# A change to a kernel

A Trainium2 kernel in raw Bass for eight cores. Each change is traced through the code before it is run; then its result is given, and at the end why.

## The inputs

From the reference program:

~~~python
D_MODEL = 1024
BATCH = 1
SEQ = 256
DEPTH = 1
DEC_BATCH = 1
DEC_SEQ = 1024
PAST_LEN = 256
GRID_W = 64
N_MOD = 6
RET_HEADS = 8
RET_DK = 64
RET_DV = 64
RET_WIDTH = RET_HEADS * RET_DV
RET_QK_WIDTH = RET_HEADS * RET_DK
RET_CHUNK = 128
RWKV_HEADS = 8
RWKV_HD = 64
RWKV_WIDTH = RWKV_HEADS * RWKV_HD
LORA_W = 64
LORA_A = 64
LORA_G = 128
CONV_W = 3
PEER_HEADS = 8
N_KEYS = 128
N_EXPERTS = N_KEYS * N_KEYS
PEER_DQ = 256
PEER_TOPK = 16
PEER_BLOCK = 128
ROPE_BASE = 10000.0
NORM_EPS = 1e-6
GN_EPS = 64e-5
IN_SIZES = (RET_QK_WIDTH, RET_QK_WIDTH, RET_WIDTH, RET_WIDTH,
            RWKV_WIDTH, RWKV_WIDTH, RWKV_WIDTH, LORA_W, LORA_A, LORA_G,
            D_MODEL, D_MODEL)
IN_COLS = sum(IN_SIZES)
IN_SPLITS = tuple(sum(IN_SIZES[:i + 1]) for i in range(len(IN_SIZES) - 1))
kernel_name = 'hybrid_retention_rwkv7_peer_diffusion_step'
~~~

The reference program's inputs, by name, type and shape, before any split over the cores:

~~~text
x_prompt: float32 [1, 256, 1024]
x_sample: float32 [1, 1024, 1024]
state_ret: float32 [1, 1, 2, 8, 64, 64]
state_rwkv: float32 [1, 1, 2, 8, 64, 64]
c: float32 [1, 1024]
c_ctx: float32 [1024]
ada_w: float32 [1, 1024, 6144]
ada_b: float32 [1, 6144]
norm1_g: float32 [1, 1024]
w_in: float32 [1, 1024, 5888]
ret_decay: float32 [1, 2, 8]
ret_gn_w: float32 [1, 512]
ret_gn_b: float32 [1, 512]
rwkv_conv: float32 [1, 3, 1536]
rwkv_w0: float32 [1, 2, 512]
rwkv_w2: float32 [1, 2, 64, 512]
rwkv_a0: float32 [1, 2, 512]
rwkv_a2: float32 [1, 2, 64, 512]
rwkv_g2: float32 [1, 128, 512]
rwkv_k_k: float32 [1, 512]
rwkv_k_a: float32 [1, 512]
rwkv_r_k: float32 [1, 8, 64]
rwkv_gn_w: float32 [1, 512]
rwkv_gn_b: float32 [1, 512]
w_br_a: float32 [1, 512, 1024]
w_br_b: float32 [1, 512, 1024]
w_out: float32 [1, 1024, 1024]
norm2_g: float32 [1, 1024]
peer_wq: float32 [1, 1024, 2048]
peer_keys: float32 [1, 8, 2, 128, 128]
peer_u: float32 [1, 16384, 1024]
peer_v: float32 [1, 16384, 1024]
final_norm_g: float32 [1024]
~~~

## The kernel

This version passes the check below. Parts that the changes do not touch are left out, as marked.

~~~python
import math
from contextlib import ExitStack
import numpy as np
import concourse.bass as bass
from concourse import mybir
from concourse.alu_op_type import AluOpType as ALU
ACT = mybir.ActivationFunctionType
AX = mybir.AxisListType
F32 = mybir.dt.float32
F32R = mybir.dt.float32r
U32 = mybir.dt.uint32
P = 128
# ... lines 13 to 16 left out
H, HD = 8, 64
PAIRS = H // 2
MODS = 6
CH = 64
OWN_CH = 3
OWN = OWN_CH * CH
SLOTS = T_LAT // CH - OWN_CH + 1
FOR = SLOTS * CH
OWN_W = OWN + 2
EDGES = OWN_W + FOR
TX = EDGES + 2 * SLOTS
# ... lines 28 to 30 left out
TM = OWN // 2
FT = (SLOTS + 1) // 2
LATENT_STARTS = [0, 171, 342, 512, 684, 832]
CTX_STARTS = [0, 64]
PT = 2 * math.ceil(T_LAT / len(LATENT_STARTS) / 2)
SHIFT = OWN - PT
TP = PT // 2
NORM_EPS, GN_EPS = 1e-6, 64e-5
DECAY = math.exp(-0.5)
BASE = 8
LEVELS = [8, 16, 32]
NL = len(LEVELS)
# ... lines 43 to 49 stand in the diff
BATCH = 32
QKV_N = 256
QKV = 6
N_KEYS = 128
TOPK = 16
LANES = [slice(0, HD), slice(HD, P)]
LANE = 2 * TOPK
TOK = P // LANE
GROUP = BATCH // TOK
def linker(eng, sem):
    count = [0]
    def link(ins, behind=0):
        count[0] += 1
        ins.then_inc(sem, 1)
        if count[0] > behind:
            eng.wait_ge(sem, count[0] - behind)
    return link
# ... lines 67 to 73 left out
    def sb(name, shape, dt=F32):
        return ctx.enter_context(nc.sbuf_tensor(name, shape, dt))
    def pb(name, shape, dt=F32):
        return ctx.enter_context(nc.psum_tensor(name, shape, dt))
    def sem(name):
        taken.append(nc.alloc_semaphore(name))
        return taken[-1]
# ... lines 81 to 100 left out
        mm = nc.tensor.matmul(out, a, b, start=start and n == 0, stop=stop and n == len(passes) - 1)
    return mm
def entry_and_wide(nc, d, g, hh, hl, h_own, w, out, raw, first, lent, rs, sq):
# ... lines 104 to 111 left out
    with ExitStack() as ctx:
        sb, pb, sem = opener(nc, ctx)
# ... lines 114 to 117 left out
        cT, sig = sb("en_cT", [P, KD]), sb("en_sig", [P, KD])
        mean, eps = sb("en_mean", [P, P]), sb("en_eps", [P, 1])
        inside = sb("wp_inside", [P, TX])
        wh, wl = ([sb(f"wp_w{q}{u}", [P, KD, P], F32R) for u in range(2)] for q in "hl")
        ps = [[pb(f"wp_ps{u}{n}", [P, 512]) for n in range(3)] for u in range(2)]
        cols, late = pb("en_cols", [P, 2 * KD]), pb("md_cols", [P, (MODS - 2) * KD])
        qkv = raw[:].rearrange("p (k n) -> p k n", k=KD)
        in_c, in_small, c_s, const_s, sq_s, sum_s, root_s, scaled_s, hi_s, full_s, low_s = (
            sem("en_" + n) for n in ("in_c", "in_small", "c", "const", "sq", "sum", "root", "scaled", "hi", "full", "low"))
        pe_sum_s, dve_sum_s, pool_sum_s, turned_s, mod_s, link_s, linkp_s = (
            sem("en_" + n) for n in ("pe_sum", "dve_sum", "pool_sum", "turned", "mod", "link", "linkp"))
        w_hi, w_lo, mm_done, copied, in_s, late_s, late_mod_s = (
            sem("wp_" + n) for n in ("whi", "wlo", "mm", "cp", "in", "late", "late_mod"))
# ... lines 131 to 152 left out
        with nc.Block() as block:
# ... lines 154 to 278 left out
            def _(dve):
# ... lines 280 to 329 left out
                V.tensor_tensor(first[1][:], qkv, first[0][:], ALU.subtract).then_inc(q_lo, 1)
                dve.wait_ge(late_s, PAIRS_OF)
                at = slice(2 * KD, MODS * KD)
                V.tensor_tensor(g["mod"][:, at], late[:], g["bias"][:, at], ALU.add).then_inc(late_mod_s, 1)
# ... lines 334 to 346 stand in the diff
        tiles = [(b, o, t) for b in range(QKV) for o, n in ((True, 2), (False, FT if b < 4 else 0)) for t in range(n)]
        last_of = {b: max(n for n, x in enumerate(tiles) if x[0] == b) for b in range(QKV)}
        def rows(o, t):
            return TM if o else (P if 2 * t + 2 <= SLOTS else CH)
# ... lines 351 to 356 stand in the diff
            @block.tensor
            def _(pe):
                for n, (b, o, t) in enumerate(tiles):
                    if b and tiles[n - 1][0] != b:
                        pe.wait_ge(w_lo, b)
                    if n >= NP:
                        pe.wait_ge(copied[n % 2], (n - NP) // 2 + 1)
# ... lines 364 to 368 left out
                    mm.then_inc(mm_done, 1)
# ... lines 370 to 374 left out
            def _(act):
                def split(b):
                    if b >= 2:
# ... lines 378 to 388 stand in the diff
            @block.vector
            def _(dve):
# ... lines 391 to 396 stand in the diff
                for n in range(1, len(tiles) + 1, 2):
                    if n < len(tiles):
# ... lines 399 to 443 stand in the diff
        ident = sb("r_ident", [P, P])
        pkv = [pb(f"r_pkv{r}", [P, PAIRS, P]) for r in range(2)]
        shared = [pb(f"r_shared{u}", [P, 512]) for u in range(2)]
# ... lines 447 to 486 stand in the diff
                sp.wait_ge(fin_s, 2)
                sp.dma_start(state_out, fin[:]).then_inc(states_stored, 16)
                sp.wait_ge(states_stored, 16)
            @block.scalar
            def _(act):
# ... lines 492 to 509 stand in the diff
                for r in range(2):
                    for j in range(PAIRS):
                        A(qd[:, r, j, :], pos[:, r, :], ACT.Exp, scale=lgp[:, r, j:j + 1]).then_inc(tab_s, 1)
                def decays(h):
                    act.wait_ge(in_l, 16 * len(late))
                    if h >= 2:
                        act.wait_ge(mask_u, h - 1)
                    for r in range(2):
                        A(mt[h % 2][:, r, :, :], diff[:, r, :, :], ACT.Exp, scale=lgr[0:TM, r, h:h + 1]).then_inc(mask_e, 1)
# ... lines 519 to 534 stand in the diff
                A(oT[:], po[:, :, 0:OWN], ACT.Copy).then_inc(tcp_s, 1)
            @block.tensor
            def _(pe):
                MM = nc.tensor.matmul
                for step, n in order:
                    if step == "narrow":
                        pe.wait_ge(in_w[n % NW], 16 * (n // NW + 1))
                        if n >= 2:
                            pe.wait_ge(copied, n - 1)
# ... lines 544 to 546 left out
                    if step == "turn":
                        if n == 0:
                            pe.wait_ge(in_c, 16 * len(consts))
                            pe.wait_ge(orot_s, 1)
                        t, a = divmod(n, 2)
                        if n >= 2:
                            pe.wait_ge(tcp_s, n - 1)
                        for j in range(PAIRS):
                            mm = nc.tensor.transpose(ptr[n % 2][:, j, :], rot[:, 2 * t + a, j * P:(j + 1) * P], ident[0:TM, 0:TM])
                        mm.then_inc(tr_s, 1)
                    if step == "foreign":
# ... lines 558 to 564 stand in the diff
                        e, j = n % 2, n // 2
                        pe.wait_ge(tcp_s, 4)
                        if n >= 2:
                            pe.wait_ge(pm_s, n - 1)
# ... lines 569 to 571 left out
                        mm.then_inc(sc_s, 1)
# ... lines 573 to 584 left out
                    if step == "last":
                        pe.wait_ge(ok_s, 1)
                        pe.wait_ge(edge_s, 1)
                        for r in range(2):
                            for j in range(PAIRS):
                                for t in range(2):
                                    mm = MM(pkv[r][:, j, :], ok[:, r, t, j * P:(j + 1) * P],
                                            own[:, t, 512 + j * P:512 + (j + 1) * P], start=(t == 0), stop=(t == 1))
                        mm.then_inc(kvo_s, 1)
            @block.vector
            def _(dve):
# ... lines 596 to 671 stand in the diff
                for r, part in ((0, FW), (1, BW)):
                    for e in range(2):
                        ins = TT(edge[LANES[e], part, :], edge[LANES[e], part, :], pkv[r][LANES[e], :, LANES[e]], ALU.add)
                ins.then_inc(edge_s, 1)
                for r in range(2):
                    ins = TT(ok[:, r].rearrange("p t (h c) -> p t h c", h=H),
# ... lines 678 to 690 stand in the diff
                           owd[:].unsqueeze(3).broadcast_to([P, 2, PAIRS, HD]), ALU.mult).then_inc(fin_s, 1)
                    if h + 4 < H:
                        dve.wait_ge(pm_s, h + 1)
                        mask_of(h + 4)
                dve.wait_ge(kvo_s, 1)
                dve.wait_ge(fin_s, 1)
# ... lines 697 to 699 left out
                ins.then_inc(fin_s, 1)
# ... lines 701 to 704 left out
NORM_CONSTANTS = {"c_blk": [P, P], "gn_wb": [P, 2, 2, PAIRS], "c_place": [P, 2]}
def foreign_operands(nc, d, shared, wide, fx, fv, fg, h_own, narrow, ahead):
    CUT = 8 * CH
# ... lines 708 to 717 stand in the diff
        lora, eps = sb("fo_lora", [P, FOR]), sb("fo_eps", [P, 1])
        blk, cols, tap, bias = (shared[n] for n in ("c_blk", "rw_cols", "rw_ftap", "rw_fbias"))
        reset, real = sb("fo_reset", [P, FOR]), sb("fo_real", [P, FOR])
# ... lines 721 to 728 left out
        ps = [pb(f"nf_ps{u}", [P, OWN_W]) for u in range(2)]
        (next_s, init_s, lora_s, zw_s, za_s, sw_s, a_s, sqr_s, n2_s, norm_s, u_s, e_s, done_s, link_s) = (
            sem("fo_" + x) for x in ("next", "init", "lora", "zw", "za", "sw", "a", "sqr", "n2", "norm", "u", "e", "done", "link"))
        kc_s, kept_s, kmid_s, vmid_s, reset_s, real_s, inw_s = (
            sem("fo_" + x) for x in ("kc", "kept", "kmid", "vmid", "reset", "real", "inw"))
        mm_done, copied = sem("nf_mm"), sem("nf_cp")
# ... lines 735 to 737 left out
        edge = lambda n, side: wide[:, n, EDGES + side * SLOTS:EDGES + (side + 1) * SLOTS].unsqueeze(2)
# ... lines 739 to 858 left out
                def values(j):
                    link(conv(fv[:, j, :], WV + j, j, 1, vmid_s))
                    dve.wait_ge(real_s, 16)
                    link(TT(fv[:, j, :], fv[:, j, :], real[:], ALU.mult))
                def decays(j):
                    u = j % 2
                    dve.wait_ge(sw_s, j + 1)
                    dve.wait_ge(reset_s, 16)
                    link(V.tensor_tensor_scan(cum[u][:], reset[:], sw[u][:], 0.0, ALU.mult, ALU.add))
                    c3 = slots(cum[u][:])
                    link(V.tensor_scalar(small[:], c3[:, :, CH - 1], -0.5, None, ALU.mult))
                    link(TT(c3, c3, over(small[:], [P, SLOTS, CH]), ALU.add))
                    TT(u2[u][:], cum[u][:], sw[u][:], ALU.subtract).then_inc(u_s, 1)
# ... lines 872 to 900 left out
        for at, src in side:
            ins = eng.tensor_tensor(tmp[:, :, at], src, tap[:, :, at], ALU.mult)
        link(ins)
        ins = eng.tensor_tensor(out, out, tmp, ALU.add)
# ... lines 905 to 907 left out
def own_operands(nc, shared, wide, narrow, ox, ov, og, bonus, ahead):
    with ExitStack() as ctx:
        sb, pb, sem = opener(nc, ctx)
        lora, eps, omka = sb("oo_lora", [P, OWN]), sb("oo_eps", [P, 1]), sb("oo_omka", [P, PAIRS])
        blk, cols, wa, reset = (shared[n] for n in ("c_blk", "rw_cols", "rw_wa", "c_oreset"))
        shape = [P, PAIRS, OWN]
# ... lines 914 to 926 stand in the diff
                              [(slice(0, OWN), x[:, :, 2:2 + OWN])], [col(3 * q + t) for t in range(3)])
        with nc.Block() as block:
            @block.sync
# ... lines 930 to 932 left out
            def _(pool):
                link = linker(pool, linkp_s)
                conv(nc.gpsimd, link, rc[:], tv[:], narrow[:, WR:WR + PAIRS, :], 0).then_inc(rc_s, 1)
# ... lines 936 to 938 left out
            def _(act):
# ... lines 940 to 943 left out
                def gates(r):
# ... lines 945 to 956 left out
                for r in range(2):
                    act.wait_ge(u_s, r + 1)
                    last = cum[:].rearrange("p j (c t) -> p j c t", t=CH)[:, :, :, CH - 1]
                    A(og[:, :, r, :], last, ACT.Exp, scale=-DECAY).then_inc(e_s, 1)
                    if r == 0:
                        act.wait_ge(bon_s, 1)
                    A(eR[:], (cum, u2)[r][:], ACT.Exp, scale=(-DECAY, DECAY)[r]).then_inc(e_s, 1)
                    act.wait_ge(e_s, 4 * r + 2)
                    A(u2[:], u2[:], ACT.Exp, scale=-DECAY).then_inc(e_s, 1)
                    A(cum[:], cum[:], ACT.Exp, scale=DECAY).then_inc(e_s, 1)
# ... lines 967 to 974 stand in the diff
                pe.wait_ge(lora_s, 2)
                def gates(r):
# ... lines 977 to 994 left out
            def _(dve):
# ... lines 996 to 1005 left out
                flat = lambda t: t[:].rearrange("p j t -> p (j t)")
                for r in range(2):
# ... lines 1008 to 1026 left out
                    TT(ox[:, :, r, QK, :], kd[:], eN[:], ALU.mult).then_inc(done_s, 1)
                    dve.wait_ge(done_s, r + 1)
                    if r == 0:
# ... lines 1030 to 1035 stand in the diff
        ("c_own_block", [P, CH // BASE]),
        ("c_blocks", [P, P]),
        ("c_mar", [P, 2, 2 * CH]),
# ... lines 1039 to 1045 left out
def rwkv(nc, constants, fx, fv, fg, ox, ov, og, yT, state_out, states_stored):
    U = 2 * PAIRS
    shape = [P, PAIRS, HD]
# ... lines 1049 to 1056 left out
    def prepare(g):
# ... lines 1058 to 1061 left out
        if groups[g][0] == "foreign":
            first = [[job("BA")], [("compact", g), job("KA")], [job("TV")]]
        else:
            first = [[job("BA0"), job("BA1")], [("compact", g), job("KA0")], [job("KA1"), job("TV")]]
        return first[0:2] + [first[2] + [job("low")], solve[0:2] + [job("TB")], solve[2:] + [job("TK")], []]
    carries = lambda i: [("carry", i, part) for part in ("X", "U", "S")] + ([("carry", i, "Y")] if i >= SLOTS else [])
    steps = sum(prepare(0), [])
    early = [("prepare", 1, name) for name in ("BA", "KA")]
    for step, row in zip(early, (4, BASE - 1)):
# ... lines 1071 to 1077 left out
        ahead = [[step for step in gap if step not in early] for gap in prepare(g + 1)]
# ... lines 1079 to 1087 left out
        sb, pb, sem = opener(nc, ctx)
        own_row, own_block, blocks, mar, lev, first, keep, cap, none, init, ident = constants.values()
# ... lines 1090 to 1101 left out
        edge, fin = sb("rw_edge", [P, U, HD]), sb("rw_fin", [P, U, HD])
        part, begin2 = fin[:].rearrange("p (r j) c -> p r j c", r=2), fin[:, 0:PAIRS, :]
# ... lines 1104 to 1107 left out
        pxu, ps = pb("rw_pxu", [P, U, CH]), pb("rw_ps", [P, U, CH])
# ... lines 1109 to 1486 left out
    shape = [P, PAIRS, OWN]
    with ExitStack() as ctx:
        sb, pb, sem = opener(nc, ctx)
# ... lines 1490 to 1493 left out
        ps = [pb(f"gn_ps{u}", [P, PAIRS, 256]) for u in range(2)]
        pg = pb("gn_pg", [P, PAIRS, 256])
        in_s, next_s, eps_s, sum_s, dev_s, sq_s, var_s, root_s, gate_s, out_s, link_s, linkp_s = (
            sem("gn_" + x) for x in ("in", "next", "eps", "sum", "dev", "sq", "var", "root", "gate", "out", "link", "linkp"))
# ... lines 1498 to 1559 left out
        sb, pb, sem = opener(nc, ctx)
        merged, t1 = sb("mg_m", [P, KD, PT]), [sb(f"mg_t{u}", [P, 2, OWN]) for u in range(2)]
        ps = [pb(f"mg_ps{u}", [P, 2, OWN]) for u in range(2)]
        po = [pb(f"mg_po{u}", [P, PT]) for u in range(2)]
# ... lines 1564 to 1567 left out
        in_x, mm_s, t_s, m_s, omm_s, out_s, next_s, link_s = (
            sem("mg_" + x) for x in ("in_x", "mm", "t", "m", "omm", "out", "next", "link"))
# ... lines 1570 to 1660 left out
def peer(nc, d, constants, w, g, h2, x1, store, stored):
# ... lines 1662 to 1665 left out
    CHUNKS = -(-TP // TOK)
    TPX = CHUNKS * TOK
# ... lines 1668 to 1673 left out
    rows = lambda n: LANE * min(TOK, TP - n % CHUNKS * TOK)
# ... lines 1675 to 1679 left out
        sb, pb, sem = opener(nc, ctx)
        keys, iota, ident, diag = constants.values()
        qT = [sb(f"ps_qT{u}", [P, PT]) for u in range(2)]
        sc = sb("ps_sc", [TP, H, 2, 2, N_KEYS])
# ... lines 1684 to 1687 left out
        top, pos = sb("ps_top", [TP, 2, TOPK]), sb("ps_pos", [TP, 2, TOPK], U32)
# ... lines 1689 to 1699 left out
        lane, mask = sb("pe_lane", [P, TOK]), sb("pe_mask", [P, GROUP, BATCH])
# ... lines 1701 to 1705 left out
        one = sb("pe_one", [TP, TPX, LANE], F32R)
# ... lines 1707 to 1721 left out
        flat = lambda x: x[:].rearrange("p h c a b -> p (h c a) b")
# ... lines 1723 to 2043 left out
def program(nc, d, out):
    blocks = lambda tensors, name: [(t[:], d[name][n]) for n, t in enumerate(tensors)]
    load = lambda tensors: [(t[:], d[name]) for name, t in tensors.items()]
    with ExitStack() as left:
        sb = lambda ctx, name, shape, dt=F32, side="left": ctx.enter_context(nc.sbuf_tensor(name, shape, dt, side=side))
        states_stored, y_stored = (nc.alloc_semaphore(n) for n in ("states_stored", "y_stored"))
# ... lines 2050 to 2053 left out
        g["one"] = sb(left, "one", [P, 1])
        h_own = sb(left, "h_own", [P, KD, OWN_W])
        x1 = h_own[:, :, 0:PT]
        with ExitStack() as mixers:
            pairs = lambda name: sb(mixers, name, [P, PAIRS, OWN])
            oT, bonus = pairs("oT"), pairs("bonus")
            fg, og = sb(mixers, "fg", [P, PAIRS, SLOTS]), sb(mixers, "og", [P, PAIRS, 2, OWN_CH])
            projected = ExitStack()
            with projected:
                normed, tokens = ExitStack(), ExitStack()
                side = lambda ctx, name, shape, dt=F32: sb(ctx, name, shape, dt, "right")
                hh = side(normed, "h_hi", [P, KD, TX], F32R)
                with ExitStack() as ctx:
                    lent = [side(ctx, f"md_lent{u}", [P, KD, ADA_N]) for u in range(4)]
                hl = side(normed, "h_lo", [P, KD, TX], F32R)
                raw = side(normed, "raw", [P, KD * QKV_N])
                with ExitStack() as ctx:
                    rs, sq = side(ctx, "en_rs", [P, TX]), [side(ctx, f"en_sq{u}", [P, TX]) for u in range(2)]
                pre = [side(normed, n, [P, KD, QKV_N], F32R) for n in ("qp_first_h", "qp_first_l")]
                first = ExitStack()
                ww = [side(first, f"wp_w{u}", [P, KD, P]) for u in range(2)]
# ... lines 2075 to 2089 stand in the diff
                foreign_operands(nc, d, {**shared, **foreign}, wide, fx, fv, fg, h_own, narrow, load(window))
                ox, ov = right(operands)("ox", [P, PAIRS, 2, 4, OWN]), right(operands)("ov", [P, PAIRS, OWN])
                constants = scan_constants(right(operands))
                own_operands(nc, {**shared, **foreign, **window}, wide, narrow, ox, ov, og, bonus, load(constants))
# ... lines 2094 to 2104 left out
def chunk_masks():
    s, t = np.arange(CH)[:, None], np.arange(CH)[None, :]
    before = [s < t, s > t]
# ... lines 2108 to 2110 left out
    both = lambda m: np.ascontiguousarray(np.tile(m, (2,) + (1,) * (m.ndim - 1)).astype(np.float32))
    return {"c_mar": both(mar), "c_lev": both(lev)}
def rope(tokens, latent):
# ... lines 2114 to 2117 left out
    cos = np.repeat(np.cos(ang)[:, :, None, :], 2, axis=2).reshape(-1, HD)
# ... lines 2119 to 2123 left out
    before, after = start, seq - start - OWN
# ... lines 2125 to 2135 left out
    rows = lambda w, n: np.ascontiguousarray(w.reshape(KD, P, n, -1).transpose(2, 1, 0, 3))
# ... lines 2137 to 2178 left out
    own = np.arange(start - 1, start + OWN + 1)
# ... lines 2180 to 2183 left out
    dist, here = np.zeros((2, FT * P), np.float32), np.zeros((2, FT * P), np.float32)
    tok = np.zeros(FT * P, np.int64)
    for s, (r, tokens, real) in enumerate(slots):
        at = slice(s * CH, (s + 1) * CH)
# ... lines 2188 to 2191 left out
    foreign = np.concatenate([inside(t) for _, t, _ in slots])
    sums_on = foreign * np.concatenate([[0], foreign[:-1]]) * (np.arange(FOR) % CH != 0)
    tiles = lambda v: np.ascontiguousarray(v.reshape(2, FT, P).transpose(2, 0, 1))
    scale = np.float32(HD ** -0.5)
    fcos, fsin = rope(tok, latent)
# ... lines 2197 to 2199 left out
    first, keep, cap, none = np.zeros((2, SLOTS)), np.ones(SLOTS), np.zeros((2, SLOTS)), np.ones(2)
# ... lines 2201 to 2217 left out
        "c_fdist": tiles(dist), "c_fhere": tiles(here), "c_steps": everywhere([start, seq - start - OWN]),
# ... lines 2219 to 2229 left out
    shared = shared_inputs(a)
# ... lines 2231 to 2240 left out
        latent, _, _, given, _ = plan(c)
        y[latent][given:given + PT] = r[c]["out_y"].reshape(PT, D)
    heads = lambda s: s.reshape(2, HD, 2, PAIRS, HD).transpose(2, 3, 0, 1, 4).reshape(2, H, HD, HD)
    ends = lambda n: np.stack([heads(r[CORES - 1][n])[0], heads(r[CORES - len(CTX_STARTS)][n])[1]])
    full = lambda s: np.ascontiguousarray(s)[None, None]
    return (y[False][None], y[True][None], full(ends("out_ret")), full(ends("out_rwkv").transpose(0, 1, 3, 2)))
~~~

## The check

Each version is built for the chip and then run in the instruction-level simulator with its race detector on. The run must end, and the outputs must be finite and agree with the reference within bounds. A version can fail by a data race, a semaphore race, a deadlock, NaN or inf, wrong values, a read of memory that it has not written, or a refusal by the build. The simulator fills memory that was never written with NaN and refuses most reads of bytes that still belong to an earlier tile.

## Change 1, to the kernel above

~~~diff
--- before.py
+++ after.py
@@ -43,7 +43,7 @@
 QA, QR, QB, QK = range(4)
 FA, FB, FK = range(3)
 WR, RG, DG, GA, GB, NARROW = 0, 4, 8, 9, 17, 25
-EARLY = RG + PAIRS
+EARLY = WR + PAIRS
 WK, WV, DWDA, WIDE = 0, 4, 8, 9
 ADA_N = 256
 MERGE_NW, PEER_NW = 3, 3
@@ -334,13 +334,22 @@
                 dve.wait_ge(late_mod_s, 1)
                 V.scalar_tensor_tensor(g["gain2"][:], g["mod"][:, 4 * KD:5 * KD], 1.0, g["n2g"][:], ALU.add, ALU.mult)\
                     .then_inc(late_mod_s, 1)
-def qkv_projection(nc, hh, hl, weights, raw, first, own, fkv):
+def decay_tables(sb):
+    return {name: sb("r_" + name, shape) for name, shape in (
+        ("lgp", [P, 2, PAIRS]), ("lgr", [P, 2, H]), ("dist", [P, 2, FT]), ("here", [P, 2, FT]), ("tmp", [P, 4, 16]),
+        ("fdec", [P, 2, FT, H]), ("tail", [TM, 2, 2]), ("odec", [TM, 2, 2, H]))}
+def qkv_projection(nc, d, decay, hh, hl, weights, raw, first, own, fkv):
     NP = 4
     with ExitStack() as ctx:
         sb, pb, sem = opener(nc, ctx)
         w = raw[:].rearrange("p (k n) -> p k n", k=KD)
         wh, wl = ([half, sb(f"qp_w{x}", [P, KD, QKV_N], F32R)] for x, half in zip("hl", first))
         ps = [pb(f"qp_ps{u}", [P, QKV_N]) for u in range(NP)]
+        lgp, lgr, dist, here, tmp, fdec, tail, odec = decay.values()
+        fcos, fsin = sb("qp_fcos", [P, FT, HD]), sb("qp_fsin", [P, FT, HD // 2])
+        turn1, turn2 = (sb(f"qp_turn{u}", [P, QKV_N]) for u in range(2))
+        in_d, in_f, abs_s, one_s, log_s, arg_s, exp_s, dec_s, link_s, linka_s, keys_s = (
+            sem("qp_" + x) for x in ("in_d", "in_f", "abs", "one", "log", "arg", "exp", "dec", "link", "linka", "keys"))
         w_hi, w_lo, mm_done, zeroed = (sem("qp_" + x) for x in ("whi", "wlo", "mm", "zeroed"))
         copied = [sem(f"qp_cp{u}") for u in range(2)]
         in_w = sem("qp_in_w")
@@ -351,6 +360,10 @@
         with nc.Block() as block:
             @block.sync
             def _(sp):
+                for t, name in ((lgp, "decay_part"), (lgr, "decay_row"), (dist, "c_fdist"), (here, "c_fhere"), (tail, "c_tail")):
+                    sp.dma_start(t[:], d[name]).then_inc(in_d, 16)
+                for t, name in ((fcos, "c_fcos"), (fsin, "c_fsin")):
+                    sp.dma_start(t[:], d[name]).then_inc(in_f, 16)
                 for b in range(2, QKV):
                     sp.wait_ge(w_lo, b - 1)
                     sp.dma_start(w, weights[b]).then_inc(in_w, 16)
@@ -378,11 +391,30 @@
                         act.wait_ge(in_w, 16 * (b - 1))
                         act.wait_ge(mm_done, last_of[b - 2] + 1)
                     nc.scalar.activation(wh[b % 2][:], w, ACT.Copy).then_inc(w_hi, 1)
+                A = nc.scalar.activation
+                link = linker(act, linka_s)
+                def logs(step):
+                    if step == 0:
+                        act.wait_ge(in_d, 80)
+                        A(tmp[:, 0, 0:8], lgp[:].rearrange("p a b -> p (a b)"), ACT.Abs)
+                        link(A(tmp[:, 1, :], lgr[:].rearrange("p a b -> p (a b)"), ACT.Abs))
+                        A(tmp[:, 2, 0:8], tmp[:, 0, 0:8], ACT.Exp, scale=-1.0)
+                        A(tmp[:, 3, :], tmp[:, 1, :], ACT.Exp, scale=-1.0).then_inc(abs_s, 1)
+                    if step == 1:
+                        act.wait_ge(one_s, 2)
+                        A(tmp[:, 2, 0:8], tmp[:, 2, 0:8], ACT.Ln)
+                        A(tmp[:, 3, :], tmp[:, 3, :], ACT.Ln).then_inc(log_s, 1)
+                    if step == 2:
+                        act.wait_ge(arg_s, 1)
+                        A(odec[:], odec[:], ACT.Exp)
+                        A(fdec[:], fdec[:], ACT.Exp).then_inc(exp_s, 1)
                 split(1)
                 for n in range(0, len(tiles), 2):
                     act.wait_ge(mm_done, n + 1)
                     out, x = copy_out(n)
                     nc.scalar.activation(out, x, ACT.Copy).then_inc(copied[0], 1)
+                    if n < 6:
+                        logs(n // 2)
                     for b in range(2, QKV):
                         if n <= last_of[b - 2] < n + 2:
                             split(b)
@@ -391,6 +423,44 @@
                 def split(b):
                     dve.wait_ge(w_hi, b)
                     nc.vector.tensor_tensor(wl[b % 2][:], w, wh[b % 2][:], ALU.subtract).then_inc(w_lo, 1)
+                V = nc.vector
+                TT = V.tensor_tensor
+                link = linker(dve, link_s)
+                def logs(step):
+                    if step == 0:
+                        dve.wait_ge(abs_s, 1)
+                        V.tensor_scalar(tmp[:, 2, 0:8], tmp[:, 2, 0:8], 1.0, None, ALU.add).then_inc(one_s, 1)
+                        V.tensor_scalar(tmp[:, 3, :], tmp[:, 3, :], 1.0, None, ALU.add).then_inc(one_s, 1)
+                    if step == 1:
+                        dve.wait_ge(log_s, 1)
+                        for lg, q, n in ((lgp, 2, 8), (lgr, 3, 16)):
+                            v = lg[:].rearrange("p a b -> p (a b)")
+                            link(V.scalar_tensor_tensor(v, v, 0.0, tmp[:, q, 0:n], ALU.min, ALU.subtract))
+                        for r in range(2):
+                            ins = TT(fdec[:, r], dist[:, r, :].unsqueeze(2).broadcast_to([P, FT, H]),
+                                     lgr[:, r, :].unsqueeze(1).broadcast_to([P, FT, H]), ALU.mult)
+                            ins = TT(odec[:, r], tail[:, r, :].unsqueeze(2).broadcast_to([TM, 2, H]),
+                                     lgr[0:TM, r, :].unsqueeze(1).broadcast_to([TM, 2, H]), ALU.mult)
+                        ins.then_inc(arg_s, 1)
+                    if step == 2:
+                        dve.wait_ge(exp_s, 1)
+                        TT(fdec[:], fdec[:], here[:].unsqueeze(3).broadcast_to([P, 2, FT, H]), ALU.mult).then_inc(dec_s, 1)
+                def turn_keys(t):
+                    if t == 0:
+                        dve.wait_ge(in_f, 32)
+                        dve.wait_ge(copied[0], last_of[1] // 2 + 1)
+                        dve.wait_ge(copied[1], (last_of[1] + 1) // 2)
+                    x = fkv[:, t, 0:2 * QKV_N]
+                    v = x.rearrange("p (h s j f) -> p h s j f", h=H, s=2, j=2)
+                    heads = x.rearrange("p (h c) -> p h c", h=H)
+                    sine = fsin[:, t, :].rearrange("p (s f) -> p s f", s=2).unsqueeze(1).broadcast_to([P, H, 2, 16])
+                    each = lambda t: t[:].rearrange("p (h s f) -> p h s f", h=H, s=2)
+                    TT(each(turn1), v[:, :, :, 0, :], sine, ALU.mult)
+                    link(TT(each(turn2), v[:, :, :, 1, :], sine, ALU.mult))
+                    link(TT(heads, heads, fcos[:, t, :].unsqueeze(1).broadcast_to([P, H, HD]), ALU.mult))
+                    TT(v[:, :, :, 0, :], v[:, :, :, 0, :], each(turn2), ALU.subtract).then_inc(keys_s, 1)
+                    TT(v[:, :, :, 1, :], v[:, :, :, 1, :], each(turn1), ALU.add).then_inc(keys_s, 1)
+                    dve.wait_ge(keys_s, 2 * t + 2)
                 if SLOTS % 2:
                     nc.vector.memset(fkv[CH:P, FT - 1, :], 0.0).then_inc(zeroed, 1)
                 split(1)
@@ -399,45 +469,41 @@
                         dve.wait_ge(mm_done, n + 1)
                         out, x = copy_out(n)
                         nc.vector.tensor_copy(out, x).then_inc(copied[1], 1)
+                    if n < 6:
+                        logs(n // 2)
+                    t = (n - last_of[1]) // 2 - 1
+                    if 0 <= t < FT:
+                        turn_keys(t)
                     for b in range(2, QKV):
                         if n - 1 <= last_of[b - 2] < n + 1:
                             split(b)
-def retention(nc, d, own, fkv, oT, h_own, narrow, state_out, states_stored, ahead):
+def retention(nc, d, decay, own, fkv, oT, h_own, narrow, state_out, states_stored, ahead):
     NW = 3
     LAST_AT = 4
-    order, blocks = [], iter([("narrow", n) for n in range(EARLY)])
-    for n, before in enumerate((4, 1, 1, 1)):
-        order += [next(blocks) for _ in range(before)] + [("turn", n)]
-    order += list(blocks) + [("foreign", 0), ("foreign", 1), ("score", 0)]
+    order = [("foreign", 0), ("foreign", 1), ("narrow", 0), ("turn", 0), ("narrow", 1), ("turn", 1), ("narrow", 2), ("turn", 2),
+             ("turn", 3), ("narrow", 3), ("score", 0)]
     for h in range(H):
         order += [("score", h + 1)] * (h + 1 < H) + [("sum", h)] + [("last", 0)] * (h == LAST_AT)
     QS, KS = slice(1024, 1536), slice(0, 512)
     with ExitStack() as ctx:
         sb, pb, sem = opener(nc, ctx)
-        lgp, lgr = sb("r_lgp", [P, 2, PAIRS]), sb("r_lgr", [P, 2, H])
-        tmp = sb("r_tmp", [P, 4, 16])
-        dist = sb("r_dist", [P, 2, FT])
-        here = sb("r_here", [P, 2, FT])
+        lgp, lgr, fdec, odec = (decay[n] for n in ("lgp", "lgr", "fdec", "odec"))
         steps = sb("r_steps", [P, 2])
         pos = sb("r_pos", [P, 2, OWN])
         diff = sb("r_diff", [TM, 4, 2, OWN])
-        tail = sb("r_tail", [TM, 2, 2])
         cos, sin = sb("r_cos", [TM, 2, 2, HD]), sb("r_sin", [TM, 2, 2, HD // 2])
-        fcos, fsin = sb("r_fcos", [P, FT, HD]), sb("r_fsin", [P, FT, HD // 2])
-        fdec = sb("r_fdec", [P, 2, FT, H])
-        odec = sb("r_odec", [TM, 2, 2, H])
         r0 = sb("r_r0", [P, 2 * PAIRS, HD])
         r0d, owd = sb("r_r0d", [P, 2, PAIRS]), sb("r_owd", [P, 2, PAIRS])
         qd = sb("r_qd", [P, 2, PAIRS, OWN])
         mt = [sb(f"r_mt{u}", [TM, 2, 2, OWN]) for u in range(2)]
-        fx, fk = sb("r_fx", [P, FT, 512]), sb("r_fk", [P, FT, 512])
+        mask = [sb(f"r_mask{u}", [TM, 2, OWN]) for u in range(4)]
+        fk = [sb(f"r_fk{u}", [P, FT, 512]) for u in range(2)]
         rot = sb("r_rot", [TM, 4, 512])
         flat = lambda t: t[:].rearrange("p t c -> p (t c)")
-        ft1, ft2 = (flat(fk)[:, q * FT * 256:(q + 1) * FT * 256].rearrange("p (t c) -> p t c", t=FT) for q in range(2))
-        t1, t2 = (flat(fk)[0:TM, q * 1024:(q + 1) * 1024].rearrange("p (t c) -> p t c", t=4) for q in range(2))
-        xc = fx[0:TM, 0:4, :]
-        ok = flat(fk)[0:TM, 0:2048].rearrange("p (r t c) -> p r t c", r=2, t=2)
+        ok = flat(fk[0])[0:TM, 0:2048].rearrange("p (r t c) -> p r t c", r=2, t=2)
         qkT = sb("r_qkT", [P, 2, PAIRS, OWN])
+        spare = qkT[0:TM].rearrange("p a j t -> p (a j t)")
+        t1, t2 = ([spare[:, (2 * u + q) * 256:(2 * u + q + 1) * 256].unsqueeze(1) for u in range(2)] for q in range(2))
         qs = qd
         edge, fin = sb("r_edge", [P, 2 * PAIRS, HD]), sb("r_fin", [P, 2 * PAIRS, HD])
         pm = [sb(f"r_pm{u}", [TM, 2, OWN]) for u in range(2)]
@@ -447,40 +513,30 @@
         ptr = [b[:, 0:PAIRS * TM].rearrange("p (j t) -> p j t", j=PAIRS) for b in shared]
         psc = [b[0:TM, 0:2 * OWN].rearrange("p (t i) -> p t i", t=2) for b in shared]
         w = [sb(f"np_w{u}", [P, KD, P]) for u in range(NW)]
-        sig = sb("np_sig", [P, PAIRS, OWN_W])
-        spare = sig[0:TM].rearrange("p j t -> p (j t)")
-        both = lambda t: t.rearrange("p (t i) -> p t i", t=2)
-        mask = [sb(f"r_mask{u}", [TM, 2, OWN])[:] for u in range(2)] + [both(spare[:, u * 2 * OWN:(u + 1) * 2 * OWN]) for u in range(2)]
         ps = [pb(f"np_ps{u}", [P, OWN_W]) for u in range(2)]
-        mm_done, copied, sig_done, silu_s, masked_s = (sem("np_" + x) for x in ("mm", "cp", "sig", "silu", "masked"))
+        mm_done, copied, masked_s = (sem("np_" + x) for x in ("mm", "cp", "masked"))
         in_w = [sem(f"np_in_w{u}") for u in range(NW)]
         next_s = sem("r_next")
         om = sb("h_om", [P, 2])
         po = pb("r_po", [P, PAIRS, 256])
-        (in_c, in_e, in_f, in_l, abs_s, dec_s, lg_s, tab_s, mask_e, mask_u, link_s, fk_s, kvf_s, orot_s, tr_s, tcp_s, ok_s,
-         kvo_s, edge_s, qs_s, sc_s, pm_s, po_s, fin_s, arg_s) = (sem("r_" + n) for n in (
-             "in_c", "in_e", "in_f", "in_l", "abs", "dec", "lg", "tab", "mask_e", "mask_u", "link", "fk", "kvf", "orot", "tr", "tcp",
-             "ok", "kvo", "edge", "qs", "sc", "pm", "po", "fin", "arg"))
+        (in_c, in_e, in_l, tab_s, mask_e, mask_u, link_s, fk_s, kvf_s, orot_s, tr_s, tcp_s, ok_s,
+         kvo_s, edge_s, qs_s, sc_s, pm_s, po_s, fin_s) = (sem("r_" + n) for n in (
+             "in_c", "in_e", "in_l", "tab", "mask_e", "mask_u", "link", "fk", "kvf", "orot", "tr", "tcp",
+             "ok", "kvo", "edge", "qs", "sc", "pm", "po", "fin"))
         FW, BW = slice(0, PAIRS), slice(PAIRS, 2 * PAIRS)
         early = ((cos, "c_cos"), (sin, "c_sin"))
-        turns = ((fcos, "c_fcos"), (fsin, "c_fsin"))
-        consts = ((lgp, "decay_part"), (lgr, "decay_row"), (dist, "c_fdist"), (here, "c_fhere"), (steps, "c_steps"),
-                  (pos, "c_pos"), (tail, "c_tail"), (ident, "c_ident"))
+        consts = ((steps, "c_steps"), (pos, "c_pos"), (ident, "c_ident"))
         late = ((diff, "c_diff"), (r0, "ret_state"), (om, "c_ohalo"))
-        LATE_AT = 4
         with nc.Block() as block:
             @block.sync
             def _(sp):
                 for t, name in early:
                     sp.dma_start(t[:], d[name]).then_inc(in_e, 16)
-                for t, name in turns:
-                    sp.dma_start(t[:], d[name]).then_inc(in_f, 16)
+                for t, name in late:
+                    sp.dma_start(t[:], d[name]).then_inc(in_l, 16)
                 for n in range(NW):
                     sp.dma_start(w[n][:], d["w_narrow"][n]).then_inc(in_w[n], 16)
                 for n in range(NW, EARLY):
-                    if n == LATE_AT:
-                        for t, name in late:
-                            sp.dma_start(t[:], d[name]).then_inc(in_l, 16)
                     sp.wait_ge(mm_done, n - NW + 1)
                     sp.dma_start(w[n % NW][:], d["w_narrow"][n]).then_inc(in_w[n % NW], 16)
                 load_ahead(sp, next_s, ahead)
@@ -492,18 +548,7 @@
                 A = nc.scalar.activation
                 for t, name in consts:
                     act.dma_start(t[:], d[name]).then_inc(in_c, 16)
-                link = linker(act, abs_s)
                 act.wait_ge(in_c, 16 * len(consts))
-                A(tmp[:, 0, 0:8], lgp[:].rearrange("p a b -> p (a b)"), ACT.Abs)
-                link(A(tmp[:, 1, :], lgr[:].rearrange("p a b -> p (a b)"), ACT.Abs))
-                A(tmp[:, 2, 0:8], tmp[:, 0, 0:8], ACT.Exp, scale=-1.0)
-                link(A(tmp[:, 3, :], tmp[:, 1, :], ACT.Exp, scale=-1.0))
-                act.wait_ge(dec_s, 2)
-                A(tmp[:, 2, 0:8], tmp[:, 2, 0:8], ACT.Ln)
-                A(tmp[:, 3, :], tmp[:, 3, :], ACT.Ln).then_inc(lg_s, 1)
-                act.wait_ge(arg_s, 2)
-                A(fdec[:], fdec[:], ACT.Exp).then_inc(tab_s, 1)
-                A(odec[:], odec[:], ACT.Exp).then_inc(tab_s, 1)
                 for r in range(2):
                     A(r0d[:, r, :], lgp[:, r, :], ACT.Exp, scale=steps[:, r:r + 1]).then_inc(tab_s, 1)
                 A(owd[:], lgp[:], ACT.Exp, scale=float(OWN)).then_inc(tab_s, 1)
@@ -519,16 +564,16 @@
                 for step, n in order:
                     if step == "narrow":
                         act.wait_ge(mm_done, n + 1)
-                        if RG <= n < RG + PAIRS:
-                            A(sig[:, n - RG, :], ps[n % 2][:], ACT.Sigmoid).then_inc(sig_done, 1)
                         A(narrow[:, n, :], ps[n % 2][:], ACT.Copy).then_inc(copied, 1)
                     if step == "turn":
                         act.wait_ge(tr_s, n + 1)
                         t, a = divmod(n, 2)
                         A(qkT[:, a, :, t * TM:(t + 1) * TM], ptr[n % 2], ACT.Copy).then_inc(tcp_s, 1)
                     if step == "foreign":
-                        decays(2 * n)
-                        decays(2 * n + 1)
+                        decays(n)
+                    if step == "score" and n == 0:
+                        decays(2)
+                        decays(3)
                     if step == "score" and n >= 4:
                         decays(n)
                 act.wait_ge(po_s, H)
@@ -558,7 +603,7 @@
                         for j in range(PAIRS):
                             pe.wait_ge(fk_s, n * PAIRS + j + 1)
                             for t in range(FT):
-                                mm = MM(pkv[n][:, j, :], fk[:, t, j * P:(j + 1) * P], fkv[:, t, 512 + j * P:512 + (j + 1) * P],
+                                mm = MM(pkv[n][:, j, :], fk[n][:, t, j * P:(j + 1) * P], fkv[:, t, 512 + j * P:512 + (j + 1) * P],
                                         start=(t == 0), stop=(t == FT - 1))
                             mm.then_inc(kvf_s, 1)
                     if step == "score":
@@ -596,76 +641,40 @@
                 V = nc.vector
                 TT = V.tensor_tensor
                 link = linker(dve, link_s)
+                def decayed_keys(r, j):
+                    at, heads = slice(j * P, (j + 1) * P), slice(2 * j, 2 * j + 2)
+                    pair = lambda t: t[:, :, at].rearrange("p t (h c) -> p t h c", h=2)
+                    TT(pair(fk[r]), pair(fkv), fdec[:, r, :, heads].unsqueeze(3).broadcast_to([P, FT, 2, HD]), ALU.mult)\
+                        .then_inc(fk_s, 1)
                 half = lambda w, j: w.rearrange("p a (b j f) -> p (a b) j f", j=2, f=16)[:, :, j, :]
                 full = lambda w: w.rearrange("p a (b f) -> p (a b) f", f=16)
-                def rotate(x, out, xc, t1, t2, cs, sn, rows, n):
+                def rotate(x, out, t1, t2, cs, sn):
                     heads = lambda a: a.rearrange("p a (h c) -> p a h c", h=H)
-                    ins = TT(heads(xc), heads(x), cs.unsqueeze(2).broadcast_to([rows, n, H, HD]), ALU.mult)
-                    for q in range(n):
-                        v = x[:, q, :].rearrange("p (h s j f) -> p h s j f", h=H, s=2, j=2)
-                        s_ = sn[:, q, :].rearrange("p (s f) -> p s f", s=2).unsqueeze(1).broadcast_to([rows, H, 2, 16])
-                        for j, t in ((0, t1), (1, t2)):
-                            ins = TT(t[:, q, :].rearrange("p (h s f) -> p h s f", h=H, s=2), v[:, :, :, j, :], s_, ALU.mult)
+                    v = x[:, 0, :].rearrange("p (h s j f) -> p h s j f", h=H, s=2, j=2)
+                    s_ = sn[:, 0, :].rearrange("p (s f) -> p s f", s=2).unsqueeze(1).broadcast_to([TM, H, 2, 16])
+                    TT(heads(out), heads(x), cs.unsqueeze(2).broadcast_to([TM, 1, H, HD]), ALU.mult)
+                    for j, t in ((0, t1), (1, t2)):
+                        ins = TT(t[:, 0, :].rearrange("p (h s f) -> p h s f", h=H, s=2), v[:, :, :, j, :], s_, ALU.mult)
                     link(ins)
-                    TT(half(out, 0), half(xc, 0), full(t2), ALU.subtract)
-                    return TT(half(out, 1), half(xc, 1), full(t1), ALU.add)
+                    TT(half(out, 0), half(out, 0), full(t2), ALU.subtract)
+                    return TT(half(out, 1), half(out, 1), full(t1), ALU.add)
+                for r in range(2):
+                    for j in range(PAIRS):
+                        decayed_keys(r, j)
                 dve.wait_ge(in_e, 16 * len(early))
                 for t in range(2):
                     for a, part in ((0, QS), (1, KS)):
                         n = slice(2 * t + a, 2 * t + a + 1)
-                        ins = rotate(own[:, t:t + 1, part], rot[:, n], xc[:, n], t1[:, n], t2[:, n], cos[:, t, a:a + 1, :],
-                                     sin[:, t, a:a + 1, :], TM, 1)
-                ins.then_inc(orot_s, 1)
-                dve.wait_ge(orot_s, 1)
-                dve.wait_ge(in_c, 16 * len(consts))
-                dve.wait_ge(abs_s, 2)
-                V.tensor_scalar(tmp[:, 2, 0:8], tmp[:, 2, 0:8], 1.0, None, ALU.add).then_inc(dec_s, 1)
-                V.tensor_scalar(tmp[:, 3, :], tmp[:, 3, :], 1.0, None, ALU.add).then_inc(dec_s, 1)
-                dve.wait_ge(lg_s, 1)
-                for lg, q, w in ((lgp, 2, 8), (lgr, 3, 16)):
-                    v = lg[:].rearrange("p a b -> p (a b)")
-                    link(V.scalar_tensor_tensor(v, v, 0.0, tmp[:, q, 0:w], ALU.min, ALU.subtract))
-                for r in range(2):
-                    TT(fdec[:, r], dist[:, r, :].unsqueeze(2).broadcast_to([P, FT, H]),
-                       lgr[:, r, :].unsqueeze(1).broadcast_to([P, FT, H]), ALU.mult)
-                    ins = TT(odec[:, r], tail[:, r, :].unsqueeze(2).broadcast_to([TM, 2, H]),
-                             lgr[0:TM, r, :].unsqueeze(1).broadcast_to([TM, 2, H]), ALU.mult)
-                    ins.then_inc(arg_s, 1)
-                dve.wait_ge(in_f, 16 * len(turns))
-                link(rotate(fkv[:, :, KS], fx[:], fx[:], ft1, ft2, fcos[:], fsin[:], P, FT))
-                dve.wait_ge(tab_s, 1)
-                link(TT(fdec[:], fdec[:], here[:].unsqueeze(3).broadcast_to([P, 2, FT, H]), ALU.mult))
-                def decayed_keys(r, j):
-                    if r:
-                        dve.wait_ge(kvf_s, j + 1)
-                    at, heads = slice(j * P, (j + 1) * P), slice(2 * j, 2 * j + 2)
-                    pair = lambda t: t[:, :, at].rearrange("p t (h c) -> p t h c", h=2)
-                    TT(pair(fk), pair(fx), fdec[:, r, :, heads].unsqueeze(3).broadcast_to([P, FT, 2, HD]), ALU.mult).then_inc(fk_s, 1)
+                        link(rotate(own[:, t:t + 1, part], rot[:, n], t1[a], t2[a], cos[:, t, a:a + 1, :], sin[:, t, a:a + 1, :]))
+                dve.sem_inc(orot_s, 1)
                 def mask_of(h):
                     dve.wait_ge(mask_e, 2 * h + 2)
                     link(TT(mt[h % 2][:], mt[h % 2][:], diff[:, 2:4], ALU.mult))
-                    TT(mask[h % 4], mt[h % 2][:, 0], mt[h % 2][:, 1], ALU.add).then_inc(mask_u, 1)
-                for j in range(PAIRS):
-                    decayed_keys(0, j)
+                    TT(mask[h % 4][:], mt[h % 2][:, 0], mt[h % 2][:, 1], ALU.add).then_inc(mask_u, 1)
                 dve.wait_ge(in_l, 16 * len(late))
-                for j in range(PAIRS):
-                    decayed_keys(1, j)
-                    if j < 2:
-                        mask_of(j)
-                    if j == 2:
-                        dve.wait_ge(copied, EARLY)
-                        dve.wait_ge(sig_done, PAIRS)
-                        TT(narrow[:, RG:RG + PAIRS, :], narrow[:, RG:RG + PAIRS, :], sig[:], ALU.mult).then_inc(silu_s, 1)
-                        dve.wait_ge(silu_s, 1)
-                v = narrow[:, 0:PAIRS, 0:OWN_W:OWN_W - 1]
-                TT(v, v, om[:].unsqueeze(1).broadcast_to([P, PAIRS, 2]), ALU.mult).then_inc(masked_s, 1)
-                for h in range(2, 4):
+                for h in range(2):
                     mask_of(h)
-                dve.wait_ge(tab_s, 13)
-                dve.wait_ge(tcp_s, 4)
-                for r in range(2):
-                    ins = TT(qs[:, r], qkT[:, 0], qd[:, r], ALU.mult)
-                ins.then_inc(qs_s, 1)
+                dve.wait_ge(tab_s, 11)
                 link(TT(edge[:].rearrange("p (r j) c -> p r j c", r=2), r0[:].rearrange("p (r j) c -> p r j c", r=2),
                         r0d[:].unsqueeze(3).broadcast_to([P, 2, PAIRS, HD]), ALU.mult))
                 dve.wait_ge(kvf_s, 2 * PAIRS)
@@ -678,13 +687,22 @@
                              rot[:, 1:4:2, :].rearrange("p t (h c) -> p t h c", h=H),
                              odec[:, r].unsqueeze(3).broadcast_to([TM, 2, H, HD]), ALU.mult)
                 ins.then_inc(ok_s, 1)
+                dve.wait_ge(tcp_s, 4)
+                for r in range(2):
+                    ins = TT(qs[:, r], qkT[:, 0], qd[:, r], ALU.mult)
+                ins.then_inc(qs_s, 1)
+                for h in range(2, 4):
+                    mask_of(h)
+                dve.wait_ge(copied, EARLY)
+                v = narrow[:, 0:PAIRS, 0:OWN_W:OWN_W - 1]
+                TT(v, v, om[:].unsqueeze(1).broadcast_to([P, PAIRS, 2]), ALU.mult).then_inc(masked_s, 1)
                 for h in range(H):
                     u = h % 2
                     dve.wait_ge(mask_u, h + 1)
                     dve.wait_ge(sc_s, h + 1)
                     if h >= 2:
                         dve.wait_ge(po_s, h - 1)
-                    TT(pm[u][:], psc[u], mask[h % 4], ALU.mult).then_inc(pm_s, 1)
+                    TT(pm[u][:], psc[u], mask[h % 4][:], ALU.mult).then_inc(pm_s, 1)
                     if h == 1:
                         dve.wait_ge(edge_s, 1)
                         TT(fin[:].rearrange("p (r j) c -> p r j c", r=2), edge[:].rearrange("p (r j) c -> p r j c", r=2),
@@ -708,10 +726,10 @@
     NW = 3
     blocks = iter(range(EARLY, NARROW))
     more = lambda n: [("narrow", next(blocks)) for _ in range(n)]
-    order = [("gates", 0)] + more(2)
+    order = [("gates", 0)] + more(3)
     for j in range(PAIRS):
         order += [("centre", j + 1)] * (j + 1 < PAIRS) + [("square", j)] + [("gates", j + 1)] * (j + 1 < PAIRS)
-        order += more(1) + [("norm", j)] + more(3 if j < PAIRS - 1 else 2)
+        order += more(1) + [("norm", j)] + more(4 if j < PAIRS - 1 else 2)
     with ExitStack() as ctx:
         sb, pb, sem = opener(nc, ctx)
         wa = sb("fo_wa", [P, SLOTS, P])
@@ -914,13 +932,14 @@
         rc, kc, kk, sq, rkk, sw, a, cum, u2, kd, tv = (
             sb("oo_" + x, shape) for x in ("rc", "kc", "kk", "sq", "rkk", "sw", "a", "cum", "u2", "kd", "tv"))
         eR = rkk
+        silu = sb("oo_silu", [P, PAIRS, OWN_W])
         small = sb("oo_small", [P, PAIRS * OWN_CH])
         zw, za, n2 = (pb("oo_" + x, [P, PAIRS, 256]) for x in ("zw", "za", "n2"))
         bn = n2
         (init_s, lora_s, zw_s, za_s, sw_s, a_s, kkr_s, sqr_s, n2_s, norm_s, rkk_s, bon_s, u_s, e_s, done_s, v_s,
-         link_s, linkp_s, rc_s, next_s, open_s) = (sem("oo_" + x) for x in (
+         link_s, linkp_s, rc_s, next_s, open_s, silu_s) = (sem("oo_" + x) for x in (
              "init", "lora", "zw", "za", "sw", "a", "kkr", "sqr", "n2", "norm", "rkk", "bon", "u", "e", "done", "v",
-             "link", "linkp", "rc", "next", "open"))
+             "link", "linkp", "rc", "next", "open", "silu"))
         col = lambda n: over(cols[:, :, n], shape)
         def conv(eng, link, out, tmp, x, q):
             return short_conv(eng, link, out, tmp, x[:, :, 1:1 + OWN], [(slice(0, OWN), x[:, :, 0:OWN])],
@@ -967,8 +986,9 @@
                     if r == 0:
                         act.wait_ge(done_s, 1)
                         gates(1)
+                        A(silu[:], narrow[:, RG:RG + PAIRS, :], ACT.Sigmoid).then_inc(open_s, 1)
                         A(narrow[:, DG:NARROW, :], narrow[:, DG:NARROW, :], ACT.Sigmoid).then_inc(open_s, 1)
-                act.wait_ge(open_s, 1)
+                act.wait_ge(open_s, 2)
             @block.tensor
             def _(pe):
                 MM = nc.tensor.matmul
@@ -1030,6 +1050,9 @@
                         dve.wait_ge(v_s, 1)
                         dve.wait_ge(bon_s, 1)
                         TT(bonus[:], bn[:, :, 0:OWN], ov[:], ALU.mult)
+                dve.wait_ge(open_s, 1)
+                TT(narrow[:, RG:RG + PAIRS, :], narrow[:, RG:RG + PAIRS, :], silu[:], ALU.mult).then_inc(silu_s, 1)
+                dve.wait_ge(silu_s, 1)
 def scan_constants(sb):
     return {name: sb("rw_" + name, shape) for name, shape in (
         ("c_own_row", [P, BASE]),
@@ -2075,15 +2098,16 @@
                 wide = sb(projected, "wide", [P, WIDE, TX])
                 entry_and_wide(nc, d, g, hh, hl, h_own, ww, wide, raw, pre, lent, rs, sq)
                 first.close()
+                decay = decay_tables(lambda name, shape: sb(tokens, name, shape))
                 own, fkv = sb(tokens, "ret_own", [TM, 2, 1536]), sb(tokens, "ret_fkv", [P, FT, 1024])
-                qkv_projection(nc, hh, hl, d["w_qkv"], raw, pre, own, fkv)
+                qkv_projection(nc, d, decay, hh, hl, d["w_qkv"], raw, pre, own, fkv)
                 normed.close()
                 right = lambda stack: lambda name, shape: sb(stack, name, shape, side="right")
                 narrow = right(left)("narrow", [P, NARROW, OWN_W])
                 shared = operand_constants(right(left), NORM_CONSTANTS)
                 operands = ExitStack()
                 foreign = operand_constants(right(operands), FOREIGN_CONSTANTS)
-                retention(nc, d, own, fkv, oT, h_own, narrow, out["ret"], states_stored, load(foreign) + load(shared))
+                retention(nc, d, decay, own, fkv, oT, h_own, narrow, out["ret"], states_stored, load(foreign) + load(shared))
                 tokens.close()
                 fx, fv = right(operands)("fx", [P, PAIRS, 3, FOR]), right(operands)("fv", [P, PAIRS, FOR])
                 window = operand_constants(lambda name, shape: sb(projected, name, shape), OWN_CONSTANTS)
~~~

### Trace

1. The diff in order.
   - `EARLY` goes from 8 to 4.
   - `decay_tables` is new: lgp, lgr, dist, here, tmp, fdec, tail, odec.
   - `qkv_projection` gains fcos, fsin, two turn buffers, 11 semaphores, seven DMAs, and `logs` on both engines plus `turn_keys` on DVE.
   - `retention` loses those tables, `fx`, `sig` and the silu. It gets two `fk`, four masks, rotation scratch in `qkT`, a new `order`, and `tab_s` 11.
   - `foreign_operands` takes more narrow blocks per gap.
   - `own_operands` gets `silu`, `silu_s` and an `open_s` target of 2.
   - The caller allocates `decay` on `tokens`.

2. Does the log chain block or race? The ACT trips n=0,2,4 and the DVE trips n=1,3,5 run steps 0,1,2.
   - ACT waits `in_d` 80, which is five DMAs of 16. It fills tmp 2 and 3 and raises `abs_s`.
   - DVE adds 1 twice, so `one_s` is 2. ACT at n=2 runs Ln and raises `log_s`.
   - DVE at n=3 links both in-place writes of lgp and lgr, fills fdec and odec, and raises `arg_s` once. ACT at n=4 waits for 1, runs Exp on odec and then fdec, and raises `exp_s`. DVE at n=5 multiplies by `here`.
   - PE tile 4 needs `copied[0]` at 1 and tile 5 needs `copied[1]` at 1. Both copies come before the log steps that block. DVE reads dist, here and tail behind `abs_s`, raised after ACT saw all 80. No cycle forms.

3. Does `turn_keys` cover every tile, after the keys are complete? T_LAT is 1024, so SLOTS = 16-3+1 = 14 and FT = 7. Blocks 0 to 3 have 9 tiles each and blocks 4 and 5 have 2, 40 in all, with `last_of[1]` = 17. At n=19, t=0; at n=25, t=3; at n=31, t=6. At n=33, t=7 is refused.
   - The first call waits `copied[0]` at 9 (even tiles 0 to 16) and `copied[1]` at 9 (odd tiles 1 to 17).
   - ACT reaches its 9th copy before split(3), and DVE split(3) is at n=17, before the first turn.
   - The body of `copy_out` is left out, but retention reads values from column 512 of `fkv`, consistent with key blocks 0 and 1. Later copies then hit other columns.

4. Is the in-place rotation ordered? Both products with sine are written and the second is linked before the cosine product overwrites x. That is linked too. Then come v0 minus turn2 and v1 plus turn1, two increments, and `wait_ge(keys_s, 2 * t + 2)`: 2 at t=0, 8 at t=3, 14 at t=6. The Trainium skill warns that the DVE drain makes no read-after-write safe; each such pair has a semaphore wait. Turn buffers hold 256 = 8*2*16 elements, which match.

5. Does the qkv phase fit? Bytes per partition, right side: hh and hl 2*35776, raw 8192, first halves 16384, together 96128. Left side: h_own 6208, oT and bonus 6144, fg and og 320, wide 40248, decay 1056, own 12288, fkv 28672, second weight halves 16384, fcos 1792, fsin 896, turns 2048, together 116056. The sum is 212184 against about 208 KiB (about 212,800), the usable size the Trainium skill gives on its SBUF page. The some 600 bytes left must hold `g` and `one`. `g` is allocated in left-out lines; its named parts are mod and bias at 192 each and six 32-byte vectors, about 576. That fits on what is printed, with a narrow margin and some risk from padding.

6. Does retention fit? `fx` plus `fk` becomes two `fk`, unchanged at 28672. sig (3104), fcos and fsin (2688) go and two masks (3072) come; the other tables only move. Usage falls.

7. Are the early foreign products fed? PE begins with foreign 0 and 1, waiting `fk_s` 1 to 8. DVE begins with exactly these eight `decayed_keys`, which need only fkv and fdec from the previous block. With separate `fk[r]`, the removed `kvf_s` wait for r=1 guards nothing. `ok` aliases `fk[0]` and is written after `wait_ge(kvf_s, 2 * PAIRS)`.

8. Can scratch in `qkT` meet ACT's copies? The four spans end at 1024 of 1536 elements. Each `rotate` is linked, its inner reads included, and only then does `dve.sem_inc(orot_s, 1)` run. PE turn 0 waits for it, and ACT writes qkT after `tr_s`. As a sequencer increment this would not prove completion, but the preceding wait already does.

9. Do masks, turns and narrow blocks deadlock?
   - ACT emits 2+1+8 = 11 `tab_s`, the new target. It then runs decays(0) and decays(1), both without `mask_u`.
   - DVE makes masks 0 and 1 after the rotations. ACT passes narrow 0 to 3 and turns 0 to 3, then decays(2) at `mask_u` 1 and decays(3) at 2.
   - DVE waits `kvf_s`, `tcp_s` 4, then makes masks 2 and 3, then waits `copied` 4, which ACT issued before decays(2). decays(4) needs `mask_u` 3 and decays(7) needs 6; DVE supplies them through `mask_of(h + 4)`.
   - PE reuses a shared bank for turn 2 after `tcp_s` 1 and for score 0 after `tcp_s` 4. Closed.

10. Are all narrow blocks computed? 3+5+5+5+3 = 21 = 25-4. The weight indexing in `foreign_operands` is in left-out lines; nothing printed contradicts the new EARLY.

11. Is the silu late or doubled? RG blocks now arrive raw. ACT writes sigmoid to `silu` and raises `open_s` to 1; the DG sigmoid raises it to 2. The ACT queue is FIFO, so 1 means silu. DVE waits 1, multiplies, and waits `silu_s`. DG:NARROW begins at 8, disjoint from 4:8. The 3104 bytes land in a phase whose printed large buffers come to about 196 KB.

12. Forecast: no fault is established. The riskiest new access is the in-place rotation of fkv beside continuing copies, closed by the two `copied` waits at 9 and by `keys_s`. The remaining doubt is the byte margin of step 5 and the left-out foreign weight indexing.

Verdict before the run: it passes the check (chance of passing: 79 in 100).

### Result

The version passed the check. It also gave the right result on a Trainium2 chip.

## Why change 1 passed

A near version deadlocked:

~~~text
DeadlockException: Deadlock detected!
simulate(): machine quiescent with 5 timeline(s) still parked — deadlock:
  Core 0: ACT is stuck at I-4137 (UnconditionalBranch, just after kernel.py:822): nf_cp (Sem124) is 17 and must be >= 21. Everything found on this core that adds to it has run; ACT I-3505 (Activation, kernel.py:822) is the last in program order.
  Core 0: DVE is stuck at I-4145 (EventSemaphore, just after kernel.py:906): barrier_Pool_Activation_PE_DVE_SP_release (Sem97) is 0 and must be >= 1. PL I-4150 (EventSemaphore, just before kernel.py:71) would add 4, but comes 1 instruction after I-4149, where PL is stuck; 11 more instructions would add to it.
[cut]
~~~

From that version to this one:

~~~diff
--- before.py
+++ after.py
@@ -727,8 +727,8 @@
     blocks = iter(range(EARLY, NARROW))
     more = lambda n: [("narrow", next(blocks)) for _ in range(n)]
-    order = [("gates", 0)] + more(2)
+    order = [("gates", 0)] + more(3)
     for j in range(PAIRS):
         order += [("centre", j + 1)] * (j + 1 < PAIRS) + [("square", j)] + [("gates", j + 1)] * (j + 1 < PAIRS)
-        order += more(1) + [("norm", j)] + more(3 if j < PAIRS - 1 else 2)
+        order += more(1) + [("norm", j)] + more(4 if j < PAIRS - 1 else 2)
     with ExitStack() as ctx:
         sb, pb, sem = opener(nc, ctx)
~~~

`EARLY = WR + PAIRS` is 4, where it was 8. `retention` therefore leaves 25 - 4 = 21 narrow blocks to `foreign_operands`, where 17 were left before. There, `order` is written with literal counts. Only that list places the work: `iter(range(EARLY, NARROW))` offers 21 blocks, but a block is issued only when `more` draws it.

In this version the draws are 3 from `more(3)`, then 1 + 4 for each of three pairs, then 1 + 2 for the last. That is 3 + 15 + 3 = 21, so every block is placed.

The near version kept `more(2)` and `more(3 if j < PAIRS - 1 else 2)`: 2 + 12 + 3 = 17, the total that suited `EARLY` 8. Its message fits exactly: ACT is parked with `nf_cp` at 17 and needing 21, and everything found that adds to it has run. The target follows the range while the copies follow `order`. The other printed line has DVE at a release barrier, which likely follows from ACT's stall.

The rule comes from the code and the message: a wait for all remaining blocks needs as many issued. The waiting line itself is left out of the print.

The pass in the simulator and the correct result on the chip are separate results. The near version on a chip: not run.

The trace in hindsight. One detail of step 9 is false: the `mask_u` count of 3 that `decays(4)` needs comes from `mask_of(2)` in `for h in range(2, 4)`, and `mask_of(h + 4)` supplies only the counts 5 and 6 for `decays(6)` and `decays(7)`; the conclusion that the chain closes stands. Step 10 decided it: "3+5+5+5+3 = 21 = 25-4" recounts correctly, and it is the count that the near version gets wrong at 17. The step did not say what a short count would cause, namely a copy semaphore stopping below its target.

The result settles two doubts for this version: the margin of some 600 bytes in step 5 was enough for the left-out tensors, and the weight indexing left open in step 10 follows the new `EARLY`. Step 3 rested on the left-out body of `copy_out`, step 5 on an estimate of about 576 bytes for `g`, and step 11 on a partial sum.

To carry over. When a change moves a boundary constant such as `EARLY` that splits numbered blocks between two phases, recount the hand-written issue list of the later phase against the new range, because a wait for the full count hangs if the list draws fewer.
